# A change to a kernel

A Trainium2 kernel in Tile for eight cores. Each change is traced through the code before it is run; then its result is given, and at the end why.

## The inputs

From the reference program:

~~~python
D_MODEL = 1024
BATCH = 1
SEQ = 1024
DEPTH = 1
CHUNK = 64
MIX_WIDTH = D_MODEL
POOL_WIDTH = D_MODEL // 2
POOL_GROUPS = 4
POOL_GROUP_DIM = POOL_WIDTH // POOL_GROUPS
POOL_WINDOWS = (2, 4, 8, 16)
GDN_WIDTH = MIX_WIDTH - POOL_WIDTH
GDN_HEADS = 4
GDN_HEAD_DIM = GDN_WIDTH // GDN_HEADS
CONV_WIDTH = 4
D_FF = 4 * D_MODEL
EPS = 1e-6
IN_WIDTH = POOL_WIDTH + 4 * GDN_WIDTH + 2 * GDN_HEADS
kernel_name = "hybrid_pool_gdn_trunk"
_drawn_inputs = setup_float32
def setup_float32(seed: int = 0) -> dict:
    key = jax.random.key(0)
    ks = jax.random.split(key, 16)
    nrm = jax.random.normal
    H, Dh = GDN_HEADS, GDN_HEAD_DIM
    x = nrm(ks[0], (BATCH, SEQ, D_MODEL), jnp.float32)
    norm_mix = 1.0 + 0.02 * nrm(ks[1], (DEPTH, D_MODEL), jnp.float32)
    w_in = nrm(ks[2], (DEPTH, D_MODEL, IN_WIDTH), jnp.float32) * D_MODEL ** -0.5
    conv_w = nrm(ks[3], (DEPTH, CONV_WIDTH, 3 * GDN_WIDTH), jnp.float32) * CONV_WIDTH ** -0.5
    w_pool = nrm(ks[4], (DEPTH, POOL_GROUPS, POOL_GROUP_DIM, POOL_GROUP_DIM), jnp.float32) * POOL_GROUP_DIM ** -0.5
    pool_scale = 1.0 + 0.1 * nrm(ks[5], (DEPTH, POOL_WIDTH), jnp.float32)
    a_log = jnp.log(jax.random.uniform(ks[6], (DEPTH, H), jnp.float32, 1.0, 16.0))
    dt = jnp.exp(jax.random.uniform(ks[7], (DEPTH, H), jnp.float32, math.log(1e-3), math.log(1e-1)))
    dt_bias = dt + jnp.log(-jnp.expm1(-dt))
    gdn_norm = 1.0 + 0.02 * nrm(ks[8], (DEPTH, Dh), jnp.float32)
    w_out = nrm(ks[9], (DEPTH, MIX_WIDTH, D_MODEL), jnp.float32) * MIX_WIDTH ** -0.5
    norm_mlp = 1.0 + 0.02 * nrm(ks[10], (DEPTH, D_MODEL), jnp.float32)
    w_up = nrm(ks[11], (DEPTH, D_MODEL, D_FF), jnp.float32) * D_MODEL ** -0.5
    w_down = nrm(ks[12], (DEPTH, D_FF, D_MODEL), jnp.float32) * D_FF ** -0.5
    norm_final = 1.0 + 0.02 * nrm(ks[13], (D_MODEL,), jnp.float32)
    return {"x": x, "norm_mix": norm_mix, "w_in": w_in, "conv_w": conv_w, "w_pool": w_pool,
            "pool_scale": pool_scale, "a_log": a_log, "dt_bias": dt_bias, "gdn_norm": gdn_norm,
            "w_out": w_out, "norm_mlp": norm_mlp, "w_up": w_up, "w_down": w_down,
            "norm_final": norm_final}
def setup_float32(seed=0):
    import zlib
    import numpy as np
    out = dict(_drawn_inputs(seed))
    spreads = {}
    factors = {'norm_mix': 3.284,
     'gdn_norm': 20.044,
     'norm_mlp': 11.431,
     'norm_final': 20.313,
     'pool_scale': 2.874}
    for name, (base, spread) in spreads.items():
        noise = np.random.default_rng([zlib.crc32(name.encode()), seed]).standard_normal(out[name].shape)
        drawn = base * np.exp(spread * noise) if base else spread * noise
        out[name] = __import__('jax').numpy.asarray(drawn.astype(out[name].dtype))
    for name, factor in factors.items():
        out[name] = (out[name] * factor).astype(out[name].dtype)
    return out
def setup_inputs():
    return {k: jnp.asarray(v).astype(jnp.bfloat16) for k, v in setup_float32(0).items()}
~~~

## The kernel

This version passes the check below. Parts that the changes do not touch are left out, as marked.

~~~python
import numpy as np
import ml_dtypes
import concourse.bass as bass
from concourse import mybir
F = mybir.ActivationFunctionType
A = mybir.AluOpType
BF = mybir.dt.bfloat16
F32 = mybir.dt.float32
G8 = [list(range(8))]
EPS = 1e-6
def input_shard_spec():
    ax = ("core_a", "core_b", "hbm")
    return {"w_up": (None, None, ax), "w_down": (None, ax, None), "norm_final": (ax,)}
def _tables():
    n = np.arange(128)
    part, free = n[:, None], n[None, :]
    ident = (part == free).astype(np.float32)
    neg = np.where(free > part, 0.0, -1e30).astype(np.float32)
    m0t = -((free > part) & (free // 8 == part // 8)).astype(np.float32)
    m0 = -((part > free) & (free // 8 == part // 8)).astype(np.float32)
    m1 = -((part > free) & (free // 32 == part // 32) & (free // 8 != part // 8)).astype(np.float32)
    m2 = -((part > free) & (free // 32 != part // 32)).astype(np.float32)
# ... lines 23 to 26 left out
    for c in range(8):
        for g, w in enumerate((2, 4, 8, 16)):
            core[c, 1 + 16 * g:17 + 16 * g] = 1.0 / np.minimum(c * 128 + np.arange(16) + 1, w)
    return table, core
def kernel(tc, ins, outs):
    nc = tc.nc
# ... lines 33 to 38 left out
    ET = mybir.EngineType
    pid = nc.sync.partition_id()
    nc.scalar.preload_act_table_set("natural_log_exp_and_others")
    with tc.sbuf_pool(name="sb", bufs=1) as sb, tc.psum_pool(name="ps", bufs=3) as ps:
        with tc.manual_schedule(engines={ET.PE, ET.SP, ET.Activation, ET.DVE}):
# ... lines 44 to 54 left out
            def T(shape, dt, name, tag=None, bufs=1):
                tag, bufs = share.get(name, (tag or name, bufs))
                return sb.tile(shape, dt, name=name, tag=tag, bufs=bufs)
            def P(tag, dt=F32):
                return ps.tile([128, 512] if dt == F32 else [128, 1024], dt, tag=tag, name="ps_" + tag, bufs=4 if tag == "l" else 2)
# ... lines 60 to 67 left out
            core = T([128, 65], F32, "core")
            nc.sync.dma_start(out=x_sb[:], in_=x[bass.ds(pid * 128, 128), :])
            halo = ((pid + 7) % 8) * 128 + 112
            xq = T([128, 128], BF, "xq")
            nc.sync.dma_start(out=xq[:], in_=x[bass.ds(halo, 16), :].rearrange("t (k c) -> (t k) c", k=8))
            nc.sync.dma_start(out=rows[8:56, :], in_=ins["conv_w"][0].rearrange("j (t p) -> (j t) p", p=128))
            nc.sync.dma_start(out=core[:], in_=d_core[bass.ds(pid, 1), :].to_broadcast([128, 65]))
            nc.sync.dma_start(out=xh[:], in_=x[bass.ds(halo, 16), :])
            w_ab = T([128, 8, 8], BF, "w_ab")
            wk = T([128, 8, 512], BF, "wk")
            nc.sync.dma_start(out=wk[:, :, 0:256], in_=w_in[:, :, 1024:1280])
            nc.sync.dma_start(out=w_ab[:], in_=w_in[:, :, 2560:2568])
            nc.sync.dma_start(out=wk[:, :, 256:512], in_=w_in[:, :, 1280:1536])
            al = T([128, 4], BF, "al")
            dtb = T([128, 4], BF, "dtb")
            nc.sync.dma_start(out=al[:], in_=ins["a_log"][:, :].to_broadcast([128, 4]))
            nc.sync.dma_start(out=dtb[:], in_=ins["dt_bias"][:, :].to_broadcast([128, 4]))
            wv = T([128, 8, 512], BF, "wv")
            nc.sync.dma_start(out=wv[:, :, 0:256], in_=w_in[:, :, 1536:1792])
            nc.sync.dma_start(out=tab[:, 1:7, :], in_=d_table[:, 1:7, :])
            nc.sync.dma_start(out=wv[:, :, 256:512], in_=w_in[:, :, 1792:2048])
            nc.sync.dma_start(out=rows2[0:4, :], in_=ins["pool_scale"][0].rearrange("(g p) -> g p", p=128))
            nc.sync.dma_start(out=rows2[4:5, :], in_=ins["gdn_norm"][:, :])
            nc.sync.dma_start(out=rows2[5:13, :], in_=ins["norm_mlp"][0].rearrange("(k p) -> k p", p=128))
            wq = T([128, 8, 512], BF, "wq")
            nc.sync.dma_start(out=wq[:], in_=w_in[:, :, 512:1024])
            wp = T([128, 8, 512], BF, "wp")
            nc.sync.dma_start(out=wp[:], in_=w_in[:, :, 0:512])
            wpool = T([128, 4, 128], BF, "wpool")
            nc.sync.dma_start(out=wpool[:], in_=ins["w_pool"][0].rearrange("g c d -> c g d"))
            wz = T([128, 8, 512], BF, "wz")
            nc.sync.dma_start(out=wz[:], in_=w_in[:, :, 2048:2560])
            wo = T([128, 8, 1024], BF, "wo")
            nc.sync.dma_start(out=wo[:], in_=ins["w_out"][0].rearrange("(k p) n -> p k n", p=128))
            wup = T([128, 8, 512], BF, "wup")
            nc.sync.dma_start(out=wup[:, 0:4, :], in_=ins["w_up"][0].rearrange("(k p) n -> p k n", p=128)[:, 0:4, :])
            wfb = T([128, 128], BF, "wfb")
            nc.sync.dma_start(out=wfb[:], in_=ins["norm_final"][:].unsqueeze(0).to_broadcast([128, 128]))
            ones_bf = T([128, 512], BF, "ones_bf")
            nc.gpsimd.memset(ones_bf[:], 1.0)
            ones = ones_bf[:, 0:128]
            epsb = T([128, 1], F32, "epsb")
            nc.gpsimd.memset(epsb[:], EPS)
            mean_bf = T([128, 128], BF, "mean_bf")
            nc.gpsimd.memset(mean_bf[:], 1.0 / 128)
            epsq = T([128, 1], F32, "epsq")
            nc.gpsimd.memset(epsq[:], EPS * EPS * 128)
            Sall = T([128, 8, 64], BF, "Sall")
            nc.gpsimd.memset(Sall[:, 0, :], 0.0)
            def act(out, in_, func, **kw):
                return nc.scalar.activation(out=out, in_=in_, func=func, **kw)
            def stt(out, in0, scalar, in1, op0, op1, **kw):
                return nc.vector.scalar_tensor_tensor(out=out, in0=in0, scalar=scalar, in1=in1, op0=op0, op1=op1, **kw)
            def tt(out, in0, in1, op, eng=None):
                return (eng or nc.vector).tensor_tensor(out=out, in0=in0, in1=in1, op=op)
            def ts(out, in0, s1, s2, op0, op1=None, eng=None):
                kw = {} if op1 is None else {"op1": op1}
                return (eng or nc.vector).tensor_scalar(out=out, in0=in0, scalar1=s1, scalar2=s2, op0=op0, **kw)
            def cp(out, in_, dve):
                return nc.vector.tensor_copy(out=out, in_=in_) if dve else act(out, in_, F.Copy)
            mm = nc.tensor.matmul
            def tr(out, in_, idn):
                return nc.tensor.transpose(out=out, in_=in_, identity=idn)
            warm = P("l")
            def warm_up(n, w=512):
                for i in range(n):
                    mm(warm[:, 0:w], lhsT=ones, rhs=ones_bf[:, 0:w], start=True, stop=True)
            warm_up(6)
            warm_up(1, 256)
            par = T([128, 72], F32, "par")
            pp = P("g", BF)
            tr(pp[:, 0:56], rows[0:56, :], tab[0:56, 0, 0:56])
            ss = T([128, 4], F32, "ss")
            r = T([128, 4], F32, "r")
            row16 = T([128, 16], F32, "row16")
            nc.vector.tensor_reduce(out=row16[:], in_=ident.rearrange("p (t k) -> p t k", k=8), axis=mybir.AxisListType.X, op=A.add)
            junk = T([128, 1024], BF, "junk")
            junkh = T([128, 1024], BF, "junkh")
            act(junk[:, 0:512], x_sb[:, 0:512], F.Square, accum_out=ss[:, 0:1])
            stt(junkh[:, 0:512], x_sb[:, 512:1024], 1.0 / 1024, x_sb[:, 512:1024], A.mult, A.mult, accum_out=ss[:, 1:2])
            ts(ss[:, 1:2], ss[:, 1:2], EPS, None, A.add)
            act(junk[:, 512:640], xq[:], F.Square, accum_out=ss[:, 2:3])
            nc.vector.tensor_copy(out=par[:, 0:56], in_=pp[:, 0:56])
            warm_up(4, 128)
            psh = P("l")
            mm(psh[0:16, 0:1], lhsT=row16[:], rhs=ss[:, 2:3], start=True, stop=True)
            warm_up(6, 128)
            def build_diag(t0, eng, lo=0, hi=16, d=None):
                d = d or T([128, 16, 128], BF, f"dg{t0}")
                for i in range(lo, hi):
                    j, h = divmod(i, 4)
                    c = 8 + j * 12 + t0 + h
                    ts(d[:, i, :], ident, par[:, c:c + 1], None, A.mult, eng=eng)
                return d
            dgk = build_diag(4, nc.vector, 0, 1)
            def build_diag_pool(t0, js=range(4), d=None):
                d = d or T([128, 16, 128], BF, f"dg{t0}")
                cols = par[:, 8:56].rearrange("p (j t) -> p j t", j=4)[:, :, t0:t0 + 4]
                for j in js:
                    tt(d[:, 4 * j:4 * j + 4, :], ident.unsqueeze(1).to_broadcast([128, 4, 128]), cols[:, j, :].unsqueeze(2).to_broadcast([128, 4, 128]), A.mult, eng=nc.gpsimd)
                return d
            dgv = build_diag_pool(8)
            dgq = build_diag_pool(0, (0,))
            act(r[:, 1:2], ss[:, 0:1], F.Ln, scale=1.0 / 1024, bias=ss[:, 1:2])
            act(r[:, 2:3], r[:, 1:2], F.Exp, scale=-0.5)
            dr = T([128, 128], BF, "dr")
            ts(dr[:], ident, r[:, 2:3], None, A.mult)
            rh = T([16, 4], F32, "rh")
            act(rh[:, 1:2], psh[0:16, 0:1], F.Ln, scale=1.0 / 1024, bias=epsb[0:16, :])
            act(rh[:, 2:3], rh[:, 1:2], F.Exp, scale=-0.5)
            drh = T([16, 16], BF, "drh")
            ts(drh[:], tab[0:16, 0, 0:16], rh[:, 2:3], core[0:16, 0:1], A.mult, A.mult)
            uT = T([128, 8, 144], BF, "uT")
            pA, pB, pH = P("g"), P("g"), P("l")
            for k in range(8):
                mm((pA if k < 4 else pB)[:, (k % 4) * 128:(k % 4) * 128 + 128], lhsT=x_sb[:, k * 128:(k + 1) * 128], rhs=dr[:], start=True, stop=True)
            warm_up(1)
            for k in range(8):
                mm(pH[:, k * 16:k * 16 + 16], lhsT=xh[:, k * 128:(k + 1) * 128], rhs=drh[:], start=True, stop=True)
            v4 = lambda p: p[:].rearrange("p (h t) -> p h t", h=4)
            tt(uT[:, 0:4, 16:144], v4(pA), par[:, 0:4].unsqueeze(2).to_broadcast([128, 4, 128]), A.mult)
            for k in range(4, 8):
                act(uT[:, k, 16:144], pB[:, (k % 4) * 128:(k % 4) * 128 + 128], F.Copy, scale=par[:, k:k + 1])
            tt(uT[:, :, 0:16], pH[:, 0:128].rearrange("p (k t) -> p k t", k=8), par[:, 0:8].unsqueeze(2).to_broadcast([128, 8, 16]), A.mult)
            warm_up(2)
        with tc.manual_schedule(engines={ET.PE, ET.SP, ET.Pool, ET.Activation}):
            def proj_mm(w, dst, h, lo=0, hi=8, off=0):
                for k in range(lo, hi):
                    mm(dst, lhsT=w[:, k, h * 128:(h + 1) * 128], rhs=uT[:, k, off:144], start=(k == 0), stop=(k == 7))
            def proj_gen(w, pr, dves, o=13):
                for hp in range(2):
                    p = P("g")
                    pv = p[:, 0:288].rearrange("p (h t) -> p h t", h=2)
                    for hh in range(2):
                        for q in range(2):
                            proj_mm(w, pv[:, hh, o:144], hp * 2 + hh, 4 * q, 4 * q + 4, o)
                            if hh and q:
                                if dves[hp] is None:
                                    ev.append((pr[:, 2 * hp:2 * hp + 2, o:144], pv[:, :, o:144]))
                                else:
                                    cp(pr[:, 2 * hp:2 * hp + 2, o:144], pv[:, :, o:144], dves[hp])
                            yield
            ev = []
            def evac():
                act(*ev.pop(0), F.Copy)
            def conv_mms(dg, pr, hp, tag="g"):
                pc = P(tag)
                for hh in range(2):
                    h = hp * 2 + hh
                    for j in range(4):
                        mm(pc[:, hh * 128:(hh + 1) * 128], lhsT=dg[:, 4 * j + h, :], rhs=pr[:, h, 13 + j:141 + j], start=(j == 0), stop=(j == 3))
                return pc
            def silu(pc, tls, hp, which):
                pr, cv, out, ex, sg = tls
                sl = slice(hp * 256, hp * 256 + 256)
                for op in which:
                    if op == "C":
                        ts(cv[:, sl], pc[:, 0:256], -40.0, None, A.max)
                    elif op == "E":
                        act(ex[:, sl], cv[:, sl], F.Exp, scale=-1.0)
                    elif op == "L":
                        act(ex[:, sl], ex[:, sl], F.Ln, bias=1.0)
                    elif op == "S":
                        act(sg[:, sl], ex[:, sl], F.Exp, scale=-1.0)
                    else:
                        tt(out[:, 2 * hp:2 * hp + 2, :].rearrange("p h t -> p (h t)"), cv[:, sl], sg[:, sl], A.mult)
            def tiles(nm):
                return (T([128, 4, 144], BF, nm + "_pr"), T([128, 512], BF, nm + "_cv"), T([128, 4, 128], BF, nm + "_T"), T([128, 512], F32, nm + "_ex"), T([128, 512], BF, nm + "_sg"))
            def run(gen, n=10 ** 6):
                for _ in range(n):
                    try:
                        next(gen)
                    except StopIteration:
                        return False
                return True
            k_pr, k_cv, kT, k_ex, k_sg = kt = tiles("k")
            gk = proj_gen(wk, k_pr, (True, True))
            run(gk, 4)
            pab = P("l")
            for k in range(8):
                mm(pab[:, 0:8], lhsT=uT[:, k, 16:144], rhs=w_ab[:, k, :], start=(k == 0), stop=(k == 7))
            expA = T([128, 4], F32, "expA")
            arg = T([128, 8], F32, "arg")
            t_a = T([128, 4], F32, "t_a")
            g = T([128, 4], F32, "g")
            sqb = T([128, 4], F32, "sqb")
            act(expA[:], al[:], F.Exp)
            tt(t_a[:], pab[:, 0:4], dtb[:], A.add)
            ts(arg[:, 4:8], pab[:, 4:8], -1.0, 40.0, A.mult, A.min)
            stt(arg[:, 0:4], t_a[:], -1.0, t_a[:], A.mult, A.min)
            act(arg[:], arg[:], F.Exp)
            act(arg[:], arg[:], F.Ln, bias=1.0)
            act(sqb[:], arg[:, 4:8], F.Exp, scale=-1.0)
            stt(g[:], t_a[:], 0.0, arg[:, 0:4], A.max, A.add)
            gh = T([128, 2, 4], BF, "gh")
            ngh = T([128, 2, 4], BF, "ngh")
            gn = T([128, 4], F32, "gn")
            tt(ngh[:, 0, :], g[:], expA[:], A.mult)
            stt(gh[:, 0, :], g[:], -1.0, expA[:], A.mult, A.mult)
            tt(gn[:], g[:], expA[:], A.mult)
            tt(ngh[:, 1, :], gn[:], ngh[:, 0, :], A.subtract)
            stt(gh[:, 1, :], gn[:], -1.0, gh[:, 0, :], A.mult, A.subtract)
            dsb = T([128, 4, 128], BF, "dsb")
            tt(dsb[:], ident.unsqueeze(1).to_broadcast([128, 4, 128]), sqb[:].unsqueeze(2).to_broadcast([128, 4, 128]), A.mult, eng=nc.gpsimd)
            build_diag_pool(0, (1, 2, 3), dgq)
            degl = T([128, 4, 128], BF, "degl")
            build_diag(4, nc.vector, 1, 10, dgk)
            run(gk)
            build_diag(4, nc.vector, 10, 16, dgk)
            v_pr, v_cv, vT, v_ex, v_sg = vt = tiles("v")
            gvp = proj_gen(wv, v_pr, (None, None))
            q_pr, q_cv, qT, q_ex, q_sg = qt = tiles("q")
            gqp = proj_gen(wq, q_pr, (None, None))
            kc = [conv_mms(dgk, k_pr, 0), conv_mms(dgk, k_pr, 1, "l")]
            silu(kc[0], kt, 0, "CEL")
            silu(kc[1], kt, 1, "CE")
            silu(kc[0], kt, 0, "SM")
            silu(kc[1], kt, 1, "LSM")
            pgc = P("l")
            for n, w in enumerate((upper, ones)):
                for a in range(2):
                    mm(pgc[:, 4 * n:4 * n + 4], lhsT=w, rhs=gh[:, a, :], start=(a == 0), stop=(a == 1))
            gcl = T([128, 8], F32, "gcl")
            gc, gl = gcl[:, 0:4], gcl[:, 4:8]
            pg = P("l")
            for a in range(2):
                mm(pg[:], lhsT=upper, rhs=ngh[:, a, :].unsqueeze(2).to_broadcast([128, 4, 128]), start=(a == 0), stop=False)
            for h in range(4):
                for a in range(2):
                    mm(pg[:, h * 128:(h + 1) * 128], lhsT=gh[:, a, h:h + 1].to_broadcast([128, 128]), rhs=upper, start=False, stop=False, skip_group_check=True)
            mm(pg[:], lhsT=ident, rhs=tab[:, 1, :].unsqueeze(1).to_broadcast([128, 4, 128]), start=False, stop=True)
            kh = T([128, 4, 128], BF, "kh")
            sqk = T([128, 512], BF, "sqk")
            rk = T([128, 512], F32, "rk")
            rkb = T([128, 512], BF, "rkb")
            pns = [None, None]
            def k_norm_a(hp):
                sl = slice(hp * 256, hp * 256 + 256)
                kv = kT[:, 2 * hp:2 * hp + 2, :].rearrange("p h t -> p (h t)")
                tt(sqk[:, sl], kv, kv, A.mult)
                pns[hp] = P("l")
                mm(pns[hp][:, 0:256], lhsT=ones, rhs=sqk[:, sl], start=True, stop=True)
            def k_norm_b(hp):
                sl = slice(hp * 256, hp * 256 + 256)
                kv = kT[:, 2 * hp:2 * hp + 2, :].rearrange("p h t -> p (h t)")
                act(rk[:, sl], pns[hp][:, 0:256], F.Ln, bias=epsb[:])
                act(rkb[:, sl], rk[:, sl], F.Exp, scale=-0.5)
                tt(kh[:, 2 * hp:2 * hp + 2, :].rearrange("p h t -> p (h t)"), kv, rkb[:, sl], A.mult)
            EG = T([128, 512], BF, "EG")
            egl = T([128, 4], F32, "egl")
            kds = T([128, 4], F32, "kds")
            nsbeg = T([128, 4], F32, "nsbeg")
            Dst = T([128, 4, 128], BF, "Dst")
            DT = T([128, 4, 128], BF, "DT")
            nc.vector.tensor_copy(out=gcl[:], in_=pgc[:, 0:8])
            act(Dst[:].rearrange("p h i -> p (h i)"), pg[:], F.Exp)
            k_norm_a(0)
            psb = P("l")
            mm(psb[:], lhsT=ones, rhs=dsb[:].rearrange("p h i -> p (h i)"), start=True, stop=True)
            tt(DT[:], psb[:].rearrange("p (h i) -> p h i", h=4), Dst[:], A.mult)
            run(gvp, 2)
            def mask(i):
                return tab[:, 1 + i, :].unsqueeze(1).to_broadcast([128, 4, 128])
            k_norm_a(1)
            run(gvp, 2)
            D0T = T([128, 4, 128], BF, "D0T")
            tt(D0T[:], DT[:], mask(1), A.mult)
            pdt = P("l", BF)
            for h in range(4):
                tr(pdt[:, h * 128:(h + 1) * 128], DT[:, h, :], ident)
            Dn = T([128, 4, 128], BF, "Dn")
            nc.vector.tensor_copy(out=Dn[:].rearrange("p h i -> p (h i)"), in_=pdt[:, 0:512])
            D0 = T([128, 4, 128], BF, "D0")
            tt(D0[:], Dn[:], mask(2), A.mult)
            D1 = T([128, 4, 128], BF, "D1")
            tt(D1[:], Dn[:], mask(3), A.mult, eng=nc.gpsimd)
            D2 = T([128, 4, 128], BF, "D2")
            tt(D2[:], Dn[:], mask(4), A.mult, eng=nc.gpsimd)
            for hp in range(2):
                k_norm_b(hp)
            run(gvp, 1)
            L0T = T([128, 4, 128], BF, "L0T")
            L0 = T([128, 4, 128], BF, "L0")
            L0I = T([128, 4, 128], BF, "L0I")
            KK = T([128, 4, 128], BF, "KK")
            L1 = T([128, 4, 128], BF, "L1")
            L2 = T([128, 4, 128], BF, "L2")
            pks = []
            for hp in range(2):
                pk = P("l")
                pks.append(pk[:, 0:256].rearrange("p (h t) -> p h t", h=2))
                for hh in range(2):
                    mm(pks[hp][:, hh, :], lhsT=kh[:, 2 * hp + hh, :], rhs=kh[:, 2 * hp + hh, :], start=True, stop=True)
                if hp == 0:
                    run(gvp, 1)
            idb2 = ident.unsqueeze(1).to_broadcast([128, 2, 128])
            run(gvp)
            for hp in range(2):
                hs = slice(2 * hp, 2 * hp + 2)
                cp(KK[:, hs, :], pks[hp], False)
                tt(L0T[:, hs, :], KK[:, hs, :], D0T[:, hs, :], A.mult)
                tt(L0[:, hs, :], KK[:, hs, :], D0[:, hs, :], A.mult)
            for hp in range(2):
                hs = slice(2 * hp, 2 * hp + 2)
                tt(L0I[:, hs, :], L0[:, hs, :], idb2, A.add)
                tt(L1[:, hs, :], KK[:, hs, :], D1[:, hs, :], A.mult, eng=nc.gpsimd)
            for hp in range(2):
                hs = slice(2 * hp, 2 * hp + 2)
                tt(L2[:, hs, :], KK[:, hs, :], D2[:, hs, :], A.mult, eng=nc.gpsimd)
            evac()
            evac()
            tt(kds[:], gl, gc, A.subtract)
            act(egl[:], gl, F.Exp)
            act(kds[:], kds[:], F.Exp)
            egc = T([128, 4], F32, "egc")
            act(egc[:], gc, F.Exp)
            stt(nsbeg[:], egc[:], -1.0, sqb[:], A.mult, A.mult)
            tt(degl[:], ident.unsqueeze(1).to_broadcast([128, 4, 128]), egl[:].unsqueeze(2).to_broadcast([128, 4, 128]), A.mult, eng=nc.gpsimd)
            Dinc = T([128, 4, 128], BF, "Dinc")
            tt(Dinc[:], Dst[:], ident.unsqueeze(1).to_broadcast([128, 4, 128]), A.add, eng=nc.gpsimd)
            rhs = T([128, 4, 256], BF, "rhs")
            kd = T([128, 4, 128], BF, "kd")
            ktok = T([128, 4, 128], BF, "ktok")
            ppr = T([128, 4, 144], F32, "ppr")
            pso = [T([128, 4, 144], F32, f"pso{i}") for i in range(2)]
            inv = T([128, 4, 128], F32, "inv")
            pl = T([128, 4, 128], BF, "pl")
            for gi, w in enumerate((2, 4, 8, 16)):
                nc.gpsimd.memset(inv[:, gi, 16:128], 1.0 / w)
            nc.gpsimd.tensor_copy(out=inv[:, :, 0:16], in_=core[:, 1:65].rearrange("p (g t) -> p g t", g=4))
            def pool_sums(part):
                prev = (ppr, pso[1], pso[0])[part]
                for i, d in (((0, 1), (1, 2)), ((2, 4),), ((3, 8),))[part]:
                    nx = pso[i % 2]
                    lo = 2 * d - 1
                    tt(nx[:, i:4, lo:144], prev[:, i:4, lo:144], prev[:, i:4, lo - d:144 - d], A.add, eng=nc.gpsimd)
                    tt(inv[:, i, :], nx[:, i, 16:144], inv[:, i, :], A.mult, eng=nc.gpsimd)
                    prev = nx
                if part == 2:
                    tt(pl[:], inv[:], ppr[:, :, 16:144], A.subtract, eng=nc.gpsimd)
            EGd = T([128, 4, 128], BF, "EGd")
            def fill_gen():
# ... lines 410 to 413 left out
                act(ktok[:].rearrange("p h t -> p (h t)"), pkt[:, 0:512], F.Copy)
                tt(rhs[:, :, 128:256], ktok[:], nsbeg[:].unsqueeze(2).to_broadcast([128, 4, 128]), A.mult, eng=nc.gpsimd)
                tt(kd[:], ktok[:], kds[:].unsqueeze(2).to_broadcast([128, 4, 128]), A.mult, eng=nc.gpsimd)
                tt(EGd[:], ident.unsqueeze(1).to_broadcast([128, 4, 128]), egc[:].unsqueeze(2).to_broadcast([128, 4, 128]), A.mult, eng=nc.gpsimd)
                v0 = conv_mms(dgv, v_pr, 0)
                yield
# ... lines 420 to 461 left out
            def link(hp, lv, prods, names, adds):
# ... lines 463 to 470 left out
                for n, nm in enumerate(names):
                    t = T([128, 2, 128], BF, f"{nm}_{lv}_{hp}", tag=f"lk{hp}{n}" if lv < 8 else None, bufs=3 if lv < 8 else 1)
                    src_ = pts[n][:, 0:256].rearrange("p (h i) -> p h i", h=2)
                    if adds[n] is None:
                        cp(t[:], src_, (n == 0) if len(names) == 2 else (hp == 0))
                    else:
                        tt(t[:], src_, adds[n], A.add)
                    outs_.append(t)
                return outs_
            I = ident
            cur, TT_ = [None, None], [None, None]
# ... lines 482 to 495 left out
            for lv, L in ((3, L1), (6, L2)):
                NN, QX = [None, None], [None, None]
# ... lines 498 to 506 left out
                for hp in range(2):
                    x_, q_ = QX[hp]
                    if lv == 6:
                        (TT_[hp],) = link(hp, 8, [lambda hh: [(x_[:, hh, :], q_[:, hh, :])]], ["TT"], [None])
                    else:
                        cur[hp] = link(hp, lv + 2, [lambda hh: [(q_[:, hh, :], x_[:, hh, :])], lambda hh: [(x_[:, hh, :], q_[:, hh, :])]], ["T", "TT"], [None, None])
                    run(fills, 1)
            dst = T([128, 8, 192], BF, "dst")
            with tc.collective(replica_groups=G8, shared_outs=[dst[:]], sems=1) as cc:
                pool_sums(0)
                pool_sums(1)
                VK = T([128, 4, 256], BF, "VK")
# ... lines 519 to 544 left out
            QE = T([128, 512], BF, "QE")
# ... lines 546 to 548 left out
            def hblk(c):
                return ph[c // 4][:, (c % 4) * 128:(c % 4) * 128 + 128]
            def z_gen():
                for h in range(4):
                    for q in range(2):
                        proj_mm(wz, pz[:, h * 128:(h + 1) * 128], h, 4 * q, 4 * q + 4, 16)
                        yield
            def x_mm(lo, hi):
                for c in range(lo, hi):
                    mm(hblk(c), lhsT=x_sb[:, c * 128:(c + 1) * 128], rhs=ident, start=(c % 4 == 0), stop=False, skip_group_check=True)
# ... lines 559 to 565 left out
        with tc.manual_schedule(engines={ET.PE, ET.SP, ET.DVE, ET.Activation}):
            qTf = qT[:].rearrange("p h t -> p (h t)")
            def step(c, prev):
                p = P("l")
                mm(p[:, 0:64], lhsT=ident, rhs=dst[:, c, 128:192], start=True, stop=False)
                mm(p[:, 0:64], lhsT=dst[:, c, 0:128], rhs=prev, start=False, stop=True)
                nc.vector.tensor_copy(out=Sall[:, c + 1, :], in_=p[:, 0:64])
            def z_exp(hp, which):
                sl = slice(hp * 256, hp * 256 + 256)
                for op in which:
                    if op == "C":
                        ts(zc[:, sl], pz[:, sl], -40.0, None, A.max)
                    elif op == "E":
                        act(zex[:, sl], zc[:, sl], F.Exp, scale=-1.0)
                    elif op == "L":
                        act(zex[:, sl], zex[:, sl], F.Ln, bias=1.0)
                    else:
                        act(zs[:, sl], zex[:, sl], F.Exp, scale=-1.0)
            pz = P("g")
# ... lines 585 to 597 left out
            QB = T([128, 192], BF, "QB")
# ... lines 599 to 626 left out
            with tc.collective(replica_groups=G8, shared_outs=[Sin[:]], sems=1) as cc:
                inc = cc.remote_dma_broadcast_einops(Sin[:], Sall[:], remote_sem=cc.sems[0], rearrange="R p S f -> S p R f")
                cc.wait_inc(cc.sems[0], inc, acquire=[Sin[:]])
            nc.gpsimd.tensor_copy(out=wup[0:1, 4, 0:1], in_=Sin[0:1, 0, 0:1])
            nc.sync.dma_start(out=wup[:, 4:8, :], in_=ins["w_up"][0].rearrange("(k p) n -> p k n", p=128)[:, 4:8, :])
            wdn = T([128, 4, 1024], BF, "wdn")
            nc.gpsimd.tensor_copy(out=wdn[0:1, 0, 0:1], in_=Sin[0:1, 0, 0:1])
            nc.sync.dma_start(out=wdn[:], in_=ins["w_down"][0].rearrange("(k p) n -> p k n", p=128))
            pqk = P("g")
            for h in range(4):
# ... lines 637 to 663 left out
            def half(hp):
                return slice(hp * 256, hp * 256 + 256)
            def wo_part(ks, last=False, cs=range(8)):
                for c in cs:
                    for k in ks:
                        mm(hblk(c), lhsT=wo[:, k, c * 128:(c + 1) * 128], rhs=mixT[:, k, :], start=False, stop=(last and k == ks[-1]), skip_group_check=True)
            def o_own(hp):
                for hh in range(2):
                    h = 2 * hp + hh
                    mm(po[hp][:, hh * 128:hh * 128 + 128], lhsT=VK[:, h, 0:128], rhs=aiT[:, h, :], start=(hh == 0), stop=False, skip_group_check=True)
            def o_state(hp):
                for hh in range(2):
                    h = 2 * hp + hh
                    mm(po[hp][:, hh * 128:hh * 128 + 128], lhsT=Sin[:, 2 * h:2 * h + 2, :], rhs=QE[:, h * 128:h * 128 + 128], start=False, stop=True, skip_group_check=True)
            def o_sums(hp):
                pno[hp] = P("g")
                mm(pno[hp][:, 0:256], lhsT=ones, rhs=sqq[:, half(hp)], start=True, stop=False)
                mm(pno[hp][:, 0:256], lhsT=mean_bf[:], rhs=sqo[:, half(hp)], start=False, stop=True)
            def gate(hp):
                stt(zg[:, half(hp)], zc[:, half(hp)], par[:, 60:61], zs[:, half(hp)], A.mult, A.mult)
                tt(og[:, half(hp)], po[hp][:, 0:256], zg[:, half(hp)], A.mult)
            def mix(hp):
                tt(mixT[:, 4 + 2 * hp:6 + 2 * hp, :].rearrange("p h t -> p (h t)"), og[:, half(hp)], rob[:, half(hp)], A.mult)
            o_own(0)
            run(gz)
            wo_part((0, 1), cs=(0, 1, 2, 3))
            o_state(0)
            z_exp(1, "EL")
            act(sqo[:, half(0)], po[0][:, 0:256], F.Square)
            gate(0)
            o_own(1)
            wo_part((0, 1), cs=(4, 5))
            z_exp(1, "S")
            o_sums(0)
            o_state(1)
            act(ro[:, half(0)], pno[0][:, 0:256], F.Ln, bias=epsq[:])
            wo_part((0, 1), cs=(6, 7))
            act(sqo[:, half(1)], po[1][:, 0:256], F.Square)
            act(rob[:, half(0)], ro[:, half(0)], F.Exp, scale=-0.5)
            gate(1)
            wo_part((2, 3), cs=range(6))
            o_sums(1)
            wo_part((2, 3), cs=(6, 7))
            act(ro[:, half(1)], pno[1][:, 0:256], F.Ln, bias=epsq[:])
            act(rob[:, half(1)], ro[:, half(1)], F.Exp, scale=-0.5)
            mix(0)
            wo_part((4, 5))
            mix(1)
            wo_part((6, 7), True)
            lens = (16, 16, 32, 32, 32)
            offs = (0, 16, 32, 64, 96)
            u2 = [T([128, 8, n], BF, f"u2_{j}") for j, n in enumerate(lens)]
            ua = [T([128, 8, 8, n], BF, f"ua_{j}") for j, n in enumerate(lens)]
            hT = T([128, 8, 128], BF, "hT")
            sqh = T([128, 8, 128], BF, "sqh")
            for j, (o, n) in enumerate(zip(offs, lens)):
                for b in range(2):
                    tt(u2[j][:, 4 * b:4 * b + 4, :], v4(ph[b])[:, :, o:o + n], par[:, 61 + 4 * b:65 + 4 * b].unsqueeze(2).to_broadcast([128, 4, n]), A.mult)
            with tc.collective(replica_groups=G8, shared_outs=[t[:] for t in ua], sems=5, stream="up") as cc:
                incs = [cc.remote_dma_broadcast_einops(ua[j][:], u2[j][:], remote_sem=cc.sems[j], repeat="R p k t -> S p R k t") for j in range(5)]
                for j in range(5):
                    cc.wait_inc(cc.sems[j], incs[j], acquire=[ua[j][:]])
            aT = T([128, 8, 4, 128], BF, "aT")
            ups = {}
            def up_mm(i):
                j = max(n for n in range(5) if offs[n] <= 16 * i)
                o = 16 * i - offs[j]
                p = P("g")
                for f in range(4):
                    for k in range(8):
                        mm(p[:, f * 128:(f + 1) * 128], lhsT=wup[:, k, f * 128:(f + 1) * 128], rhs=ua[j][:, :, k, o:o + 16], start=(k == 0), stop=(k == 7))
                ups[i] = p
            def up_evac(i):
                rl = sb.tile([128, 512], BF, name="rl", bufs=2)
                act(rl[:], ups.pop(i)[:], F.Relu)
                tt(aT[:, i].rearrange("p f t -> p (f t)"), rl[:], rl[:], A.mult)
            hc = T([128, 8, 128], BF, "hc")
            r2a = T([128, 8, 128], F32, "r2a", tag="wo")
            r2c = T([128, 8], F32, "r2c")
            warm = P("l")
            warm_up(5)
            for b in range(2):
                act(hT[:, 4 * b:4 * b + 4, :], v4(ph[b]), F.Copy)
            for b in range(2):
                act(sqh[:, 4 * b:4 * b + 4, :], hT[:, 4 * b:4 * b + 4, :], F.Square)
            up_mm(0)
            up_evac(0)
            up_mm(1)
            pss = P("l")
            for k in range(8):
                mm(pss[:, 0:128], lhsT=ones, rhs=sqh[:, k, :], start=(k == 0), stop=(k == 7))
            r2 = T([128, 128], F32, "r2")
            act(r2[:], pss[:, 0:128], F.Ln, scale=1.0 / 1024, bias=epsb[:])
            act(r2[:], r2[:], F.Exp, scale=-1.0)
            up_evac(1)
            with tc.collective(replica_groups=G8, shared_outs=[hc[:], r2a[:]], sems=2, stream="aux") as cc:
                i0 = cc.remote_dma_broadcast_einops(hc[:], hT[:], remote_sem=cc.sems[0], rearrange="R p S c -> S p R c")
                i1 = cc.remote_dma_broadcast_einops(r2a[:], r2[:], remote_sem=cc.sems[1], repeat="R p f -> S p R f")
                cc.wait_inc(cc.sems[0], i0, acquire=[hc[:]])
                cc.wait_inc(cc.sems[1], i1, acquire=[r2a[:]])
            hs = T([128, 8, 8, 16], BF, "hs", tag="x_sb")
            nc.gpsimd.tensor_copy(out=hs[:], in_=hc[:].rearrange("p r (i t) -> p i r t", i=8))
            out = outs[0][0].rearrange("(r t) c -> r t c", r=8)
            rcv = [T([128, 4, 8, 128], BF, "rcv0", tag="wv"), T([128, 4, 8, 128], BF, "rcv1", tag="wq")]
            ga = [T([128, 4, 8, 65], F32, "ga0", tag="wp"), T([128, 4, 8, 65], F32, "ga1", tag="wz")]
        with tc.manual_schedule(engines={ET.PE, ET.SP, ET.Activation, ET.DVE}), tc.collective(replica_groups=G8, shared_outs=[t[:] for t in rcv + ga], sems=16, stream="tail") as cc:
            rfs = [None] * 8
            parts, pts = {}, {}
            def down_mm(R):
                ps_ = [P("l"), P("l")]
                for n in range(2):
                    for k in range(4):
                        mm(ps_[n][:], lhsT=aT[:, R, k, :], rhs=wdn[:, k, n * 512:n * 512 + 512], start=(k == 0), stop=(k == 3))
                parts[R] = sb.tile([128, 1024], BF, name="part", tag="dg", bufs=3), ps_
            def down_copy(R, n):
                part, ps_ = parts[R]
                cp(part[:, n * 512:n * 512 + 512], ps_[n][:], False)
                if n == 1:
                    dst_ = rcv[R // 4][:, R % 4]
                    inc = cc.remote_dma_broadcast_einops(dst_, part[:].rearrange("p (s c) -> p s c", s=8), remote_sem=cc.sems[2 * R], rearrange="R p S c -> S p R c")
                    cc.wait_inc(cc.sems[2 * R], inc, acquire=[dst_])
            def residual_mm(R):
                pt = pts[R] = P("h")
                mm(pt[:, 0:128], lhsT=hs[:, R].rearrange("p r t -> p (r t)"), rhs=ident, start=True, stop=True)
            def residual_scale(R):
                dg_ = sb.tile([128, 8, 16], F32, name="dg_", bufs=1)
                stt(dg_[:], r2a[:, :, 16 * R:16 * R + 16], 1.0, ident.rearrange("p (r t) -> p r t", r=8), A.mult, A.mult, accum_out=r2c[:, R:R + 1])
            def gather(R):
                pt = pts.pop(R)
                q = rcv[R // 4][:, R % 4]
                a4 = sb.tile([128, 4, 128], BF, name="a4", bufs=2)
                a2 = sb.tile([128, 2, 128], BF, name="a2", bufs=2)
                a1 = sb.tile([128, 128], BF, name="a1", bufs=2)
                y = sb.tile([128, 128], F32, name="y", bufs=2)
                msg = sb.tile([128, 65], F32, name="msg", bufs=3)
                tt(a4[:], q[:, 0:4, :], q[:, 4:8, :], A.add)
                tt(a2[:], a4[:, 0:2, :], a4[:, 2:4, :], A.add)
                tt(a1[:], a2[:, 0, :], a2[:, 1, :], A.add)
                stt(y[:], a1[:], r2c[:, R:R + 1], pt[:, 0:128], A.mult, A.add)
                act(junk[:, 0:128], y[:], F.Square, accum_out=msg[:, 64:65])
                tt(msg[:, 0:64].bitcast(BF), y[:], wfb[:], A.mult)
                dst_ = ga[R // 4][:, R % 4]
                inc = cc.remote_dma_broadcast_einops(dst_, msg[:], remote_sem=cc.sems[2 * R + 1], repeat="R p f -> S p R f")
                cc.wait_inc(cc.sems[2 * R + 1], inc, acquire=[dst_])
            def final_a(R):
                q = ga[R // 4][:, R % 4]
                rf = rfs[R] = sb.tile([128, 1], F32, name="rf", bufs=3)
                nc.vector.tensor_reduce(out=rf[:], in_=q[:, :, 64], axis=mybir.AxisListType.X, op=A.add)
                act(rf[:], rf[:], F.Ln, scale=1.0 / 1024, bias=epsb[:])
                act(rf[:], rf[:], F.Exp, scale=-0.5)
            def final_b(R):
                q = ga[R // 4][:, R % 4]
                fin = sb.tile([128, 8, 128], BF, name="fin", tag="f2", bufs=4)
                for n in range(2 if R == 7 else 1):
                    a, b = (4 * n, 4 * n + 4) if R == 7 else (0, 8)
                    ts(fin[:, a:b, :], q[:, a:b, 0:64].bitcast(BF), rfs[R][:], None, A.mult)
                    nc.sync.dma_start(out=out[:, 16 * R:16 * R + 16, 128 * a:128 * b], in_=fin[:, a:b, :].rearrange("p s c -> p (s c)"))
            def final(R):
                final_a(R)
                final_b(R)
            scales = {1: (0, 1, 2), 2: (3, 4), 3: (5, 6), 4: (7,)}
            for i in range(6):
                down_mm(i)
                down_copy(i, 0)
                down_copy(i, 1)
                up_mm(i + 2)
                residual_mm(i)
                for n in scales.get(i, ()):
                    residual_scale(n)
                if i >= 2:
                    final_a(i - 2)
                if i >= 1:
                    gather(i - 1)
                if i >= 2:
                    final_b(i - 2)
                up_evac(i + 2)
            down_mm(6)
            residual_mm(6)
            down_copy(6, 0)
            down_copy(6, 1)
            gather(5)
            down_mm(7)
            residual_mm(7)
            final_a(4)
            down_copy(7, 0)
            down_copy(7, 1)
            gather(6)
            final_b(4)
            final_a(5)
            gather(7)
            final_b(5)
            final(6)
            final(7)
~~~

## The check

Each version is built for the chip and then run in the instruction-level simulator with its race detector on. The run must end, and the outputs must be finite and agree with the reference within bounds. A version can fail by a data race, a semaphore race, a deadlock, NaN or inf, wrong values, a read of memory that it has not written, or a refusal by the build. The simulator fills memory that was never written with NaN and refuses most reads of bytes that still belong to an earlier tile. Tile gives a tile its slot at its first write; tiles of one tag take their slots in the order in which the code first writes them, while other ready work may be reordered; a deadlock over slots is found when the kernel is built.

## Change 1, to the kernel above

~~~diff
--- before.py
+++ after.py
@@ -258,15 +258,17 @@
             act(arg[:], arg[:], F.Exp)
             act(arg[:], arg[:], F.Ln, bias=1.0)
             act(sqb[:], arg[:, 4:8], F.Exp, scale=-1.0)
-            stt(g[:], t_a[:], 0.0, arg[:, 0:4], A.max, A.add)
+            def gstt(out, in0, scalar, in1, op0, op1):
+                return nc.gpsimd.scalar_tensor_tensor(out=out, in0=in0, scalar=scalar, in1=in1, op0=op0, op1=op1)
+            gstt(g[:], t_a[:], 0.0, arg[:, 0:4], A.max, A.add)
             gh = T([128, 2, 4], BF, "gh")
             ngh = T([128, 2, 4], BF, "ngh")
             gn = T([128, 4], F32, "gn")
-            tt(ngh[:, 0, :], g[:], expA[:], A.mult)
-            stt(gh[:, 0, :], g[:], -1.0, expA[:], A.mult, A.mult)
-            tt(gn[:], g[:], expA[:], A.mult)
-            tt(ngh[:, 1, :], gn[:], ngh[:, 0, :], A.subtract)
-            stt(gh[:, 1, :], gn[:], -1.0, gh[:, 0, :], A.mult, A.subtract)
+            tt(ngh[:, 0, :], g[:], expA[:], A.mult, eng=nc.gpsimd)
+            gstt(gh[:, 0, :], g[:], -1.0, expA[:], A.mult, A.mult)
+            tt(gn[:], g[:], expA[:], A.mult, eng=nc.gpsimd)
+            tt(ngh[:, 1, :], gn[:], ngh[:, 0, :], A.subtract, eng=nc.gpsimd)
+            gstt(gh[:, 1, :], gn[:], -1.0, gh[:, 0, :], A.mult, A.subtract)
             dsb = T([128, 4, 128], BF, "dsb")
             tt(dsb[:], ident.unsqueeze(1).to_broadcast([128, 4, 128]), sqb[:].unsqueeze(2).to_broadcast([128, 4, 128]), A.mult, eng=nc.gpsimd)
             build_diag_pool(0, (1, 2, 3), dgq)
@@ -817,7 +819,7 @@
                 for n in range(2 if R == 7 else 1):
                     a, b = (4 * n, 4 * n + 4) if R == 7 else (0, 8)
                     ts(fin[:, a:b, :], q[:, a:b, 0:64].bitcast(BF), rfs[R][:], None, A.mult)
-                    nc.sync.dma_start(out=out[:, 16 * R:16 * R + 16, 128 * a:128 * b], in_=fin[:, a:b, :].rearrange("p s c -> p (s c)"))
+                    (nc.scalar if n else nc.sync).dma_start(out=out[:, 16 * R:16 * R + 16, 128 * a:128 * b], in_=fin[:, a:b, :].rearrange("p s c -> p (s c)"))
             def final(R):
                 final_a(R)
                 final_b(R)
~~~

### Trace

1. Hunks in order.
 - Hunk 1a: a helper `gstt` is added, calling `nc.gpsimd.scalar_tensor_tensor`. `g[:]` ([128,4] F32) moves from VectorE to GpSimd.
 - Hunk 1b: `ngh[:, 0, :]`, `gh[:, 0, :]`, `gn`, `ngh[:, 1, :]` and `gh[:, 1, :]` (BF, BF, F32, BF, BF) move to GpSimd. Tiles, tags, shapes, indices and operators are the same.
 - Hunk 2: the `out` DMA in `final_b` is issued by `nc.scalar` when `n` is 1, otherwise by `nc.sync`. No tile, tag or collective semaphore changes.

2. Operands of the moved instructions. Does any of them lie in PSUM, which the Trainium skill's PSUM page says GpSimd cannot touch? `g` reads `t_a` and `arg[:, 0:4]`; both come from `T(...)`, which allocates in `sb`. `expA`, `gn`, `gh` and `ngh` are also `T` tiles. The PSUM tile `pab` is read by `tt(t_a[:], pab[:, 0:4], dtb[:], A.add)` and `ts(arg[:, 4:8], pab[:, 4:8], ...)`, neither of which has `eng=`, so both stay on VectorE. No PSUM operand crosses over.

3. Shapes and instruction form. In `gstt(g[:], t_a[:], 0.0, arg[:, 0:4], A.max, A.add)`, output and both tensors are [128,4] and the scalar is an immediate. `gh[:, 0, :]` is [128,4] with a row of 8 bf16 elements, starting at byte 0; `gh[:, 1, :]` starts at byte 8. Both are multiples of 2. Partitions come from dim 0 with 128 rows. The helper's parameters match the call in `stt`, without the `accum_out` keyword that only other calls use. All three `gstt` calls pass six positional arguments, and the helper has six parameters.

4. Is `scalar_tensor_tensor` available to GpSimd? The other Pool computations in the printed lines are `memset`, `tensor_copy` and `tensor_tensor`, so this instruction type is new there. The Trainium skill does not say that GpSimd refuses it, nor list it as accepted. It describes GpSimd elementwise work as legal but slower, computing in fp32 on the ordinary path. The operators max, add, mult and subtract are plain arithmetic. This remains a build risk without a line that shows refusal.

5. Values. `g` is max(t_a, 0) plus the log term; `ngh[0]` is bf16(g·expA); `gn` is g·expA in fp32; `ngh[1]` is bf16(gn − ngh[0]). `gh[0]` is bf16((−g)·expA), and `gh[1]` is bf16(−gn − gh[0]). The high and low halves still sum to ±gn to the same precision, since outputs are rounded to the same dtypes. None of the operands is an integer, so the exact-integer path is not involved. The formula is identical term by term.

6. Writers before reads. `t_a` is written by VectorE; `arg` is written by VectorE in both halves, then by two `act` calls (Exp, then Ln with bias 1.0). `expA` is written by `act(expA[:], al[:], F.Exp)`. Each is traced before the `gstt` that reads it, so Tile sees the read after write across engines and emits the semaphore. `sqb`'s read of `arg[:, 4:8]` does not overlap a new write.

7. Pool-to-Pool chain: `g` → `ngh[0]`, `gn` → `ngh[1]`, `gh[1]`. The GpSimd page warns that consecutive Pool instructions do not order the eight cores when one reads partitions another core wrote. Here every instruction covers partitions 0–127 and is elementwise, so core k reads only 16k..16k+15, which it wrote itself. That also leaves Tile's tracked dependencies covering completion. The warned case does not arise.

8. Pool order in this block. `manual_schedule(engines={ET.PE, ET.SP, ET.Pool, ET.Activation})` includes Pool, so the code order is kept there: `g`, `ngh[0]`, `gh[0]`, `gn`, `ngh[1]`, `gh[1]`, `dsb`, `build_diag_pool(0, (1, 2, 3), dgq)`, later `D1`, `D2`. Could the six instructions at the front close a cycle? `g` waits for ACT's Ln on `arg`, whose ACT predecessors are `uT` copies and `expA`; those need `pB` and `al`. `arg` needs VectorE's work on `pab`. `pab` is filled by PE straight after `run(gk, 4)`, whose `p` is evacuated by VectorE (`(True, True)`), a non-manual engine. `uT`'s inputs come from `par`, `x_sb`, `dr`, `xh` and `drh`. None of these awaits `dsb`, `dgq[4:]` or any later Pool instruction. `dgv` and the first piece of `dgq` were issued in the block before. The chain ends in loads, so no cycle forms.

9. The other side: who now waits on Pool? `pgc` and `pg` read `gh`, `ngh` on PE, after `conv_mms(dgk, ...)` for both halves. `dgk` is built on VectorE, and `silu` uses ACT and VectorE. PE stalling at `pgc` delays `gvp`, but Pool's six instructions need nothing from beyond `pgc`. Slots of tag "l": `pab`, `kc[1]`, `pgc`, `pg` are four first writes in order; `pab` is released by its two VectorE reads and `kc[1]` by its VectorE clamp `"C"`. None of those releases waits on Pool. The next "l" tile, `pns[0]`, takes a slot freed by such a read. Slot pressure is unaffected.

10. `share` may rename tags for `g`, `gh` or `gn`; its contents are left out. The tag and size of each tile are unchanged, and an inherited slot's release is tracked by accessor whichever engine writes. VectorE's non-manual reordering loses only these six instructions, so nothing it still runs depends on them by queue position.

11. Hunk 2, trips. For R = 0 and R = 6, `range(1)` gives n = 0, so `nc.sync` with a, b = 0, 8: columns 0:1024. For R = 7, n = 0 stays on sync with columns 0:512, and n = 1 goes to scalar with columns 512:1024, rows 112:128. The two destinations are disjoint. The source is `fin[:, 4:8, :]`, written by `ts(fin[:, a:b, :], ...)` on VectorE for the same a, b just before. The read after write crosses engines and is tracked.

12. Is an ACT-issued DMA legal? The DMA page states that SP and ACT both issue HWDGE DMAs, plain copies included. There is no cast: `fin` is BF and `out` receives the kernel's BF result. Its partition dim is 128, while `out` has (r=8, t=16, c); the same rearranged form as the sync half, and far below 65,535 descriptors per engine.

13. ACT ordering. This DMA sits after `final_a(7)`'s two `act` calls, the last ACT work in the printed code. It waits on VectorE's `ts`, which needs `rfs[7]`, already produced by ACT before it. No ACT instruction follows to be blocked, and nothing later writes `fin`. Since the two halves write separate DRAM bytes, completion on different queues needs no mutual order. No collective semaphore is involved: `cc.sems` indices 14 and 15 for R = 7 are met by the earlier broadcasts.

14. Weighing. No ordering, slot or value fault follows. The riskiest new access is Pool's `gstt` on `t_a` and `arg`: its ordering closes by the traced ACT and VectorE writes into `T` tiles, and `t_a`/`pab` being handled on VectorE keeps PSUM away from Pool. What stays open is only builder acceptance of that instruction on GpSimd. The forecast is that the version passes.

Verdict before the run: it passes the check (chance of passing: 82 in 100).

### Result

The version was refused by the build.

~~~text
ValueError: I-287: Engine Pool is invalid for TensorScalarPtr instruction. Must be DVE. A scalar_tensor_tensor runs only on the Vector engine (DVE), and the compiler refuses the program. Use nc.vector.scalar_tensor_tensor
~~~

## Trying a fix

Step 4 found this build risk and left it open. The message's Pool and scalar_tensor_tensor are the helper gstt's `nc.gpsimd.scalar_tensor_tensor`, used for g and both halves of gh. A repair can run those three on VectorE; one line in gstt does, leaving ngh, gn and the scalar-issued DMA as moved.

~~~diff
--- before.py
+++ after.py
@@ -260,5 +260,5 @@
             act(sqb[:], arg[:, 4:8], F.Exp, scale=-1.0)
             def gstt(out, in0, scalar, in1, op0, op1):
-                return nc.gpsimd.scalar_tensor_tensor(out=out, in0=in0, scalar=scalar, in1=in1, op0=op0, op1=op1)
+                return nc.vector.scalar_tensor_tensor(out=out, in0=in0, scalar=scalar, in1=in1, op0=op0, op1=op1)
             gstt(g[:], t_a[:], 0.0, arg[:, 0:4], A.max, A.add)
             gh = T([128, 2, 4], BF, "gh")
~~~

No scalar_tensor_tensor is left on Pool, and the other moved instructions are tensor_tensor, which Pool already runs here with mult and subtract is also used there. The chain now crosses from VectorE to Pool at g and back at gn; Tile tracks both. Both Pool inputs come from work that needs no later Pool instruction, so no cycle forms. A fault hidden behind the refusal, such as the ACT-issued DMA, seems unlikely. Chance of passing: 91 in 100.

The patched version passed the check.

The run confirms that the build accepts the remaining three moved `tt` calls on Pool and the `nc.scalar` DMA, though it tested neither alone; the patched version was not run on a chip. The patch cures the fault. It gives up half of the arithmetic move: `g` and both halves of `gh` return to VectorE. Another place is `gh` itself, the negation of `ngh`, as a Pool `tt` subtraction from zeros.

## Why change 1 failed

The deciding rule, that a scalar_tensor_tensor runs only on the Vector engine, comes from the message. Operands, shapes and operators do not enter into it: immediates and SBUF tiles on legal partitions are refused all the same. Before the change these three operations went through `stt`, which is fixed to `nc.vector`, and that kept them legal.

On a chip. The build refuses this version, so no program exists and nothing reaches a chip.

The trace in hindsight. Step 4 reached the right place and let it go. It noted that the instruction was new to Pool among the printed lines, then wrote "This remains a build risk without a line that shows refusal" and reasoned from "plain arithmetic", as if legal operators made an instruction legal on any engine. Step 14 carried the point as merely open and forecast a pass.

The printed code held a hint, not a proof. The helpers `tt` and `ts` take `eng=None`, while `stt` has no `eng`. Before the change, the printed Pool computations were `memset`, `tensor_copy` and `tensor_tensor`. A form that needed its own new wrapper to reach Pool deserved more weight than 18 percent.

The trace's conclusions on operands, slots and the DMA agree with the pass: hunk 2's `nc.scalar` DMA stands in the patched version. The order of all six instructions on Pool, which steps 7 and 8 traced, was never run.

To carry over. When a change moves an instruction to another engine, check the instruction type against that engine before its operands and ordering: scalar_tensor_tensor is accepted on VectorE only, while tensor_tensor built on Pool here.
